# A change to a kernel

A Trainium2 kernel in Tile. Each change is traced through the code before it is run; then its result is given, and at the end why.

## The reference

~~~python
import jax, jax.numpy as jnp
from jax import lax
import numpy as np
D_MODEL = 1024
BATCH = 1
SEQ = 2048
DEPTH = 1
HEAD_DIM = 64
N_HEADS_A = 8
N_KV_A = 2
N_HEADS_B = 8
N_KV_B = 2
WIDTH_A = N_HEADS_A * HEAD_DIM
WIDTH_B = N_HEADS_B * HEAD_DIM
MIX_WIDTH = WIDTH_A + WIDTH_B
Q_BLOCK = 128
WINDOW = 128
GRID_W = 64
ROPE_THETA = 10000.0
EPS = 1e-6
D_FF = ((8 * D_MODEL + 3 * 256 - 1) // (3 * 256)) * 256
IN_COLS = (N_HEADS_A + 2 * N_KV_A + N_HEADS_B + 2 * N_KV_B) * HEAD_DIM
SPLITS = tuple(int(s) for s in np.cumsum([WIDTH_A, N_KV_A * HEAD_DIM, N_KV_A * HEAD_DIM,
                                           WIDTH_B, N_KV_B * HEAD_DIM])[:])
kernel_name = "hybrid_axial_global_windowed_sink_gqa_encoder"
def rms_norm(x, g):
    xf = x.astype(jnp.float32)
    y = xf * lax.rsqrt(jnp.mean(xf * xf, axis=-1, keepdims=True) + EPS)
    return (y * g.astype(jnp.float32)).astype(x.dtype)
def apply_rope(x, ang):
    cos = jnp.cos(ang)[None, :, None, :].astype(x.dtype)
    sin = jnp.sin(ang)[None, :, None, :].astype(x.dtype)
    x1, x2 = jnp.split(x, 2, axis=-1)
    return jnp.concatenate([x1 * cos - x2 * sin, x2 * cos + x1 * sin], axis=-1)
def global_attention(q, k, v):
    B, S, Hq, D = q.shape
    Hkv = k.shape[2]
    G = Hq // Hkv
    nb = S // Q_BLOCK
    qb = q.reshape(B, nb, Q_BLOCK, Hkv, G, D).transpose(1, 0, 2, 3, 4, 5)
    scale = D ** -0.5
    def one_block(qi):
        s = jnp.einsum('bqkgd,bskd->bkgqs', qi, k).astype(jnp.float32) * scale
        p = jax.nn.softmax(s, axis=-1).astype(v.dtype)
        return jnp.einsum('bkgqs,bskd->bqkgd', p, v)
    o = lax.map(one_block, qb)
    return o.transpose(1, 0, 2, 3, 4, 5).reshape(B, S, Hq * D)
def window_attention(q, k, v, sink):
    B, S, Hq, D = q.shape
    Hkv = k.shape[2]
    G = Hq // Hkv
    nb = S // Q_BLOCK
    C = 3 * Q_BLOCK
    qb = q.reshape(B, nb, Q_BLOCK, Hkv, G, D)
    pad = ((0, 0), (Q_BLOCK, Q_BLOCK), (0, 0), (0, 0))
    kp = jnp.pad(k, pad).reshape(B, nb + 2, Q_BLOCK, Hkv, D)
    vp = jnp.pad(v, pad).reshape(B, nb + 2, Q_BLOCK, Hkv, D)
    kb = jnp.concatenate([kp[:, :-2], kp[:, 1:-1], kp[:, 2:]], axis=2)
    vb = jnp.concatenate([vp[:, :-2], vp[:, 1:-1], vp[:, 2:]], axis=2)
    scale = D ** -0.5
    s = jnp.einsum('bnqkgd,bnckd->bnkgqc', qb, kb).astype(jnp.float32) * scale
    blk = jnp.arange(nb)[:, None, None]
    qpos = blk * Q_BLOCK + jnp.arange(Q_BLOCK)[None, :, None]
    kpos = (blk - 1) * Q_BLOCK + jnp.arange(C)[None, None, :]
    valid = (jnp.abs(kpos - qpos) <= WINDOW) & (kpos >= 0) & (kpos < S)
    s = jnp.where(valid[None, :, None, None], s, -jnp.inf)
    sink_l = sink.astype(jnp.float32).reshape(1, 1, Hkv, G, 1, 1)
    m = jnp.maximum(jnp.max(s, axis=-1, keepdims=True), sink_l)
    e = jnp.exp(s - m)
    den = jnp.sum(e, axis=-1, keepdims=True) + jnp.exp(sink_l - m)
    p = (e / den).astype(v.dtype)
    o = jnp.einsum('bnkgqc,bnckd->bnqkgd', p, vb)
    return o.reshape(B, S, Hq * D)
def setup_inputs(seed: int = 0) -> dict:
    key = jax.random.key(seed)
    ks = jax.random.split(key, 16)
    f32 = jnp.float32
    def gain(k, n):
        return 1.0 + 0.05 * jax.random.normal(k, (DEPTH, n), f32)
    def dense(k, fan_in, fan_out):
        return jax.random.normal(k, (DEPTH, fan_in, fan_out), f32) * fan_in ** -0.5
    return {
        "x": jax.random.normal(ks[0], (BATCH, SEQ, D_MODEL), f32),
        "norm_mix_pre": gain(ks[1], D_MODEL),
        "w_in": dense(ks[2], D_MODEL, IN_COLS),
        "q_norm_a": gain(ks[3], HEAD_DIM),
        "k_norm_a": gain(ks[4], HEAD_DIM),
        "sink_b": 0.5 * jax.random.normal(ks[5], (DEPTH, N_HEADS_B), f32),
        "group_norm_a": gain(ks[6], WIDTH_A),
        "group_norm_b": gain(ks[7], WIDTH_B),
        "w_out": dense(ks[8], MIX_WIDTH, D_MODEL),
        "norm_mix_post": gain(ks[9], D_MODEL),
        "norm_ffn_pre": gain(ks[10], D_MODEL),
        "w_gate": dense(ks[11], D_MODEL, D_FF),
        "w_up": dense(ks[12], D_MODEL, D_FF),
        "w_down": dense(ks[13], D_FF, D_MODEL),
        "norm_ffn_post": gain(ks[14], D_MODEL),
    }
def reference(x, norm_mix_pre, w_in, q_norm_a, k_norm_a, sink_b, group_norm_a, group_norm_b,
              w_out, norm_mix_post, norm_ffn_pre, w_gate, w_up, w_down, norm_ffn_post):
    B, S, _ = x.shape
    rows = S // GRID_W
    t = jnp.arange(S, dtype=jnp.float32)
    row = jnp.broadcast_to(jnp.arange(rows, dtype=jnp.float32)[:, None], (rows, GRID_W)).reshape(S)
    col = jnp.broadcast_to(jnp.arange(GRID_W, dtype=jnp.float32)[None, :], (rows, GRID_W)).reshape(S)
    ax_pairs = HEAD_DIM // 4
    freq_ax = ROPE_THETA ** (-jnp.arange(ax_pairs, dtype=jnp.float32) / ax_pairs)
    ang_axial = jnp.concatenate([row[:, None] * freq_ax[None, :], col[:, None] * freq_ax[None, :]], axis=-1)
    n_pairs = HEAD_DIM // 2
    freq_1d = ROPE_THETA ** (-jnp.arange(n_pairs, dtype=jnp.float32) / n_pairs)
    ang_1d = t[:, None] * freq_1d[None, :]
    for l in range(DEPTH):
        h = rms_norm(x, norm_mix_pre[l])
        proj = h @ w_in[l]
        qa, ka, va, qb, kb, vb = jnp.split(proj, SPLITS, axis=-1)
        qa = apply_rope(rms_norm(qa.reshape(B, S, N_HEADS_A, HEAD_DIM), q_norm_a[l]), ang_axial)
        ka = apply_rope(rms_norm(ka.reshape(B, S, N_KV_A, HEAD_DIM), k_norm_a[l]), ang_axial)
        va = va.reshape(B, S, N_KV_A, HEAD_DIM)
        out_a = global_attention(qa, ka, va)
        qb = apply_rope(qb.reshape(B, S, N_HEADS_B, HEAD_DIM), ang_1d)
        kb = apply_rope(kb.reshape(B, S, N_KV_B, HEAD_DIM), ang_1d)
        vb = vb.reshape(B, S, N_KV_B, HEAD_DIM)
        out_b = window_attention(qb, kb, vb, sink_b[l])
        mixed = jnp.concatenate([rms_norm(out_a, group_norm_a[l]),
                                 rms_norm(out_b, group_norm_b[l])], axis=-1) @ w_out[l]
        x = x + rms_norm(mixed, norm_mix_post[l])
        h = rms_norm(x, norm_ffn_pre[l])
        f = (jax.nn.silu(h @ w_gate[l]) * (h @ w_up[l])) @ w_down[l]
        x = x + rms_norm(f, norm_ffn_post[l])
    return x
_drawn_inputs = setup_inputs
def setup_inputs(seed=0):
    import zlib
    import numpy as np
    out = dict(_drawn_inputs(seed))
    spreads = {}
    factors = {'sink_b': 8.0}
    for name, (base, spread) in spreads.items():
        noise = np.random.default_rng([zlib.crc32(name.encode()), seed]).standard_normal(out[name].shape)
        drawn = base * np.exp(spread * noise) if base else spread * noise
        out[name] = __import__('jax').numpy.asarray(drawn.astype(out[name].dtype))
    for name, factor in factors.items():
        out[name] = (out[name] * factor).astype(out[name].dtype)
    return out
~~~

## The kernel

This version passes the check below. Parts that the changes do not touch are left out, as marked.

~~~python
from contextlib import ExitStack
import numpy as np
import concourse.bass as bass
import concourse.tile as tile
from concourse import mybir
from concourse.masks import make_identity
from concourse._compat import with_exitstack
F32 = mybir.dt.float32
F32R = mybir.dt.float32r
AF = mybir.ActivationFunctionType
ALU = mybir.AluOpType
AX = mybir.AxisListType
PSUM = bass.MemoryType.PSUM
DRAM = bass.MemoryType.DRAM
P = 128
S = 2048
D = 1024
NT = S // P
NK = D // P
HD = 64
DFF = 2816
NFF = DFF // P
CH = 512
NCH = S // CH
TPC = CH // P
EPS = 1e-6
SAFE_SCORE = 40.0
AHEAD = 3
LATE = 2
HP = 0
GAP = 400
LAG = AHEAD + LATE + 7
POOL_KT = tuple(k for k in range(NT) if k not in (7, 14, 15))
DVE_HI = ()
PREP_NS = 500
P1W = 18000
MX_NS = 200
TAILW = 18000
KV_NS = 3500
ES_ROW = 96
B0 = 432
BLAG = 2
PB = 2
GU_ORDER = (1, 6, 2, 7, 5, 4, 3)
FX_P = (1, 6)
W_BUFS = 5
WD_BUFS = 18
TAIL = 3
XR = 3
def f32(ap):
    return ap.bitcast(F32)
def r32(ap):
    return ap.bitcast(F32R)
ROWS = (slice(0, HD), slice(HD, P))
def mix(*streams):
    live = [[0.0, total, gen] for total, gen in streams]
    while live:
        s = min(live, key=lambda e: e[0] / e[1])
        try:
            s[0] += next(s[2])
        except StopIteration:
            live.remove(s)
def chain(*gens):
    for g in gens:
        yield from g
class Layer:
    def __init__(self, ctx, tc, ins, out):
# ... lines 68 to 71 left out
        dram = ctx.enter_context(tc.tile_pool(name="dram", bufs=1, space=DRAM))
        def scratch(name, shape, n):
            return [dram.tile(shape, F32, name=f"{name}{i}") for i in range(n)]
# ... lines 75 to 85 left out
        cp = ctx.enter_context(tc.tile_pool(name="const", bufs=1))
        self.sm = ctx.enter_context(tc.tile_pool(name="small", bufs=3))
        self.ident = cp.tile([P, P], F32, name="ident")
        make_identity(nc, self.ident)
        self.z1 = cp.tile([P, P], F32R, name="z1")
        nc.vector.memset(f32(self.z1)[:, 0:HD], 0.0)
        nc.vector.memset(f32(self.z1)[:, HD:P], 1.0)
        self.ones2 = cp.tile([P, 2], F32, name="ones2")
        nc.vector.memset(self.ones2, 1.0)
        self.mhalf = cp.tile([P, 16], F32, name="mhalf")
        nc.vector.memset(self.mhalf, -0.5)
        self.sink_b = cp.tile([P, 8], F32, name="sink_b")
        self.sink_c = cp.tile([8, 1], F32, name="sink_c")
        self.flag = cp.tile([1, 1], mybir.dt.int32, name="flag")
        self.gg = cp.tile([P, 8], F32, name="gg")
        self.gpre = cp.tile([P, NK], F32, name="gpre")
        self.gf = cp.tile([P, NK], F32, name="gf")
    def pool(self, name, bufs=1, side="left", psum=False):
        kw = {"space": PSUM} if psum else {}
        c = ExitStack()
        p = c.enter_context(self.tc.tile_pool(name=name, bufs=bufs, side=side, reuse_waits="tile", **kw))
        return p, c.close
    def load(self, dst, src, eng=None):
        (eng or self.nc.sync).dma_start(out=dst, in_=src)
    def bcast_row(self, dst, src):
        self.load(dst, src.partition_broadcast(P))
    def rsqrt(self, out, ssq, n, w):
        nc = self.nc
        ms = self.sm.tile([P, 16], F32, tag="ms", name="ms")
        nc.vector.tensor_scalar(ms[:, :w], ssq, 1.0 / n, EPS, op0=ALU.mult, op1=ALU.add)
        nc.gpsimd.tensor_tensor(out, ms[:, :w], self.mhalf[:, :w], op=ALU.pow)
    def bank(self, pool, tag, bufs=1):
        return pool.tile([P, 512], F32, tag=tag, bufs=bufs, name=tag)
    def mm_bank(self):
        return self.bank(self.ps, "mm", 3)
    def run(self):
        nc, tc = self.nc, self.tc
        self.ps, close_ps = self.pool("ps", psum=True)
        self.bp, close_b = self.pool("bp", 2)
        ps_p, close_pp = self.pool("ps_p", psum=True, side="right")
        self.ps_p = ps_p
        self.wp, close_wp = self.pool("wp", 2)
        self.wq, close_wq = self.pool("wq", 1, side="right")
        self.load(self.gpre, self.i["norm_mix_pre"].rearrange("(k p) -> p k", p=P))
        self.xts, self.pre, self.nat = {}, {}, {}
# ... lines 131 to 136 left out
        for g in (self.prep(0), self.prep(1)):
            for _ in g:
                pass
        mix((2 * 15552, self.proj((0, 1))), (24000, self.wait(20000, self.prep(2))))
        for t in range(2, NT):
            b = []
            last = t == NT - 1
            if t == 2:
                b += [self.heads(0), self.late_rope(1), self.heads(1)]
            else:
                if t >= 3 and not last:
                    b += [self.battn(t - 3), self.bfin(t - 3)]
                b += [self.heads(t - 1)]
            b += [self.prep(t + 1)] if t + 1 < NT else []
            if not last:
                b += [self.bmax(t - 2)]
            mix((15552, self.proj((t,))), (P1W, chain(*b)))
        close_wq()
        close_pp()
        close_kv = self.open_kv()
        self.load_kv(0)
        b = [self.battn(NT - 4), self.bfin(NT - 4), self.bmax(NT - 3), self.battn(NT - 3), self.bfin(NT - 3),
             self.heads(NT - 1)]
        for _ in chain(*b):
            pass
        close_wp()
        close_a = self.open_a(False)
        tail = chain(self.bmax(NT - 2), self.battn(NT - 2), self.bfin(NT - 2),
                     self.bmax(NT - 1), self.battn(NT - 1), self.bfin(NT - 1))
        mix((TAILW, tail), (36000, self.take(32 + LAG)), (36000, self.rest_kv()))
        close_b()
        self.rest(close_a, close_kv, close_ps)
        reg = nc.values_load(self.flag[0:1, 0:1], min_val=0, max_val=1)
        with tc.If(reg > 0):
            self.general()
    def general(self):
        self.ps, close_ps = self.pool("ps", psum=True)
        close_kv = self.open_kv()
        for q in range(NT // 4):
            self.load_kv(q)
        close_a = self.open_a(True)
        self.shifts()
        for _ in self.take(32 + LAG):
            pass
        self.rest(close_a, close_kv, close_ps)
    def open_a(self, general):
        self.shifted = general
        self.ap, close_a = self.pool("ap", 2, side="right")
        self.ps_a, self.close_pa = self.pool("ps_a", psum=True, side="right")
        self.stream = self.attn()
        self.unit = 0
        return close_a
    def rest(self, close_a, close_kv, close_ps):
        self.op, close_op = self.pool("op", 2)
        self.load_w_out()
        self.ffn_consts(self.op)
        early = {6 + (i * 8) // 8: i for i in range(8)}
        for t in range(1, NT):
            side = [self.outproj(t - 1)]
            if t in early:
                side.append(self.ffn_prep(early[t], lambda: self.op.tile([P, D], F32, tag="xr", bufs=XR, name="xr"),
                                          lambda: self.bank(self.ps_a, "ow")))
            mix((33000, self.take(32 * t + 32 + LAG)), (11300 + 9 * GAP + 8 * PREP_NS * (len(side) - 1), chain(*side)))
        for _ in self.take(1 << 30):
            pass
        close_a()
        close_kv()
        close_ps()
        self.wg = self.i["w_gate"].rearrange("(k p) n -> p k n", p=P)
        self.wu = self.i["w_up"].rearrange("(k p) n -> p k n", p=P)
        self.fx, close_fx = self.pool("fx", side="right")
        self.ps_g, close_g = self.pool("ps_g", psum=True)
        self.ngu = 0
        for _ in self.outproj(NT - 1):
            pass
        close_op()
        self.close_pa()
        self.fl, close_fl = self.pool("fl")
        self.ps_h, close_h = self.pool("ps_h", psum=True, side="right")
        self.ffn_consts(self.fl)
        NJ = NFF // 2
        for c in range(2):
            X = {}
            def sweep(c=c, X=X):
                for j in range(NJ):
                    yield from self.gate_up(c, j, X, j == 0)
            if c == 0:
                prep = chain(*(self.ffn_prep(t, self.st, self.gu_bank) for t in range(8, NT)))
                mix((NJ * 56 * 648, sweep()), (8 * 9 * PREP_NS, self.wait(3000, prep)))
            else:
                for _ in sweep():
                    pass
        close_fl()
        close_fx()
        self.fd, close_fd = self.pool("fd", side="right")
        self.gfp = self.fd.tile([P, D], F32, tag="gfp", bufs=1, name="gfp")
        self.bcast_row(self.gfp, self.i["norm_ffn_post"])
        self.down()
        close_fd()
        close_h()
        close_g()
    def wait(self, ns, gen):
        yield ns
        yield from gen
    def small_consts(self):
        nc = self.nc
        gains = self.sm.tile([1, 2, HD], F32, tag="gains", bufs=1, name="gains")
        big = self.sm.tile([1, 4], F32, tag="big", bufs=1, name="big")
# ... lines 245 to 258 left out
    def b_consts(self):
        nc, bp = self.nc, self.bp
        self.G = self.wp.tile([P, 2, 2, HD], F32, tag="G", bufs=1, name="G")
# ... lines 262 to 266 left out
        self.band = bp.tile([P, 3 * P], F32, tag="band", bufs=1, name="band")
# ... lines 268 to 272 left out
        self.VB = [bp.tile([P, 2, 2, P], F32R, tag=f"VB{r}", bufs=1, name=f"VB{r}") for r in range(self.NR)]
        self.K2B = [bp.tile([HD + 1, 2, P], F32R, tag=f"K2B{r}", bufs=1, name=f"K2B{r}") for r in range(self.NR)]
# ... lines 275 to 278 left out
        self.va = [self.wp.tile([P, 2, 192], F32R, tag=f"va{r}", bufs=1, name=f"va{r}") for r in range(1)]
        self.K2A = [self.wp.tile([HD + 1, 2, P], F32R, tag=f"K2A{r}", bufs=1, name=f"K2A{r}") for r in range(1)]
# ... lines 281 to 284 left out
    def load_w_in(self, k0, k1):
        nc, wp = self.nc, self.wp
        w_in = self.i["w_in"].rearrange("(k p) n -> p k n", p=P)
        if k0 == 0:
            self.w_hi = self.wq.tile([P, NK, 1536], F32R, tag="w_hi", bufs=1, name="w_hi")
            self.w_lo = self.wq.tile([P, NK, 1536], F32R, tag="w_lo", bufs=1, name="w_lo")
        for k in range(k0, k1):
            for n in range(3):
                raw = self.bp.tile([P, 512], F32, tag=("pf", "ph", "pl")[n], bufs=(2, PB, PB)[n], name="wraw")
# ... lines 294 to 307 left out
    def load_x(self, t):
        if t < NT and t not in self.xts:
            if t == 1:
                x_t = self.wp.tile([P, 2, 640], F32, tag="nat", bufs=1, name="x_t")
                x_t = x_t.rearrange("p a b -> p (a b)")[:, 0:D]
            else:
                x_t = self.wp.tile([P, D], F32, tag="x", bufs=1, name="x_t")
            self.load(x_t, self.i["x"][t * P:(t + 1) * P, :])
            self.xts[t] = x_t
    def prep(self, t):
# ... lines 318 to 320 left out
        tab = wp.tile([P, 4, HD], F32, tag="tab", name="tab")
        self.load(tab, self.i["rope"][t * P:(t + 1) * P])
        hl = []
        for h in range(2):
# ... lines 325 to 328 left out
            xh = wp.tile([P, 4, P], F32R, tag="xh", bufs=4, name="xh")
            xl = wp.tile([P, 4, P], F32R, tag="xl", bufs=4, name="xl")
# ... lines 331 to 335 left out
        ssq = sm.tile([P, 1], F32, tag="ssq", name="ssq")
        nc.scalar.activation(x_t, x_t, AF.Square, accum_out=ssq)
        rstd = sm.tile([P, 2], F32, tag="rstd", name="rstd")
        self.rsqrt(rstd[:, 0:1], ssq, D, 1)
        nc.vector.tensor_scalar(rstd[:, 1:2], rstd[:, 0:1], 0.125, None, op0=ALU.mult)
        TA = wp.tile([P, 2, 2, HD], F32, tag="TA", bufs=2, name="TA")
# ... lines 342 to 344 left out
    def proj(self, tiles):
        nc = self.nc
        pq = {}
        for j, t in enumerate(tiles):
            pq[t] = [self.bank(self.ps_p, "pp", 3) if j == 0 else self.mm_bank() for _ in range(3)]
        for k in range(NK):
            for j, (wn, first, last) in enumerate(((0, True, False), (1, False, False), (0, False, True))):
                w = (self.w_hi, self.w_lo)[wn]
                for t in tiles:
                    lhs = self.pre[t][0][k // 4][j // 2][:, k % 4, :]
                    for n in range(3):
                        nc.tensor.matmul(pq[t][n], lhsT=lhs, rhs=w[:, k, n * 512:(n + 1) * 512],
                                         start=(k == 0 and first), stop=(k == NK - 1 and last))
                    yield 648
        for j, t in enumerate(tiles):
            self.evac(t, pq[t])
            if j == 0:
                self.rope(t)
    def evac(self, t, pq):
        nc = self.nc
        rstd = self.pre[t][1]
        nat = self.wp.tile([P, 2, 640], F32, tag="nat", bufs=1, name="nat")
        kv = pq[2].rearrange("p (a b) -> p a b", a=2)
# ... lines 368 to 378 left out
    def late_rope(self, t):
        self.rope(t)
        return
        yield
    def rope(self, t):
# ... lines 384 to 388 left out
        sq = wp.tile([P, 640], F32, tag="rs", bufs=1, name="sq")
        nc.scalar.activation(sq, a, AF.Square)
        ss = sm.tile([P, 10], F32, tag="ss", name="ss")
        nc.vector.tensor_reduce(ss, sq.rearrange("p (h d) -> p h d", d=HD), axis=AX.X, op=ALU.add)
        f = sm.tile([P, 10], F32, tag="f", name="f")
        self.rsqrt(f, ss, HD, 10)
        res = []
        for grp in (1, 0):
# ... lines 397 to 399 left out
            rc = wp.tile([P, 640], F32, tag=f"rc{grp}", bufs=1, name="rc")
            rs = wp.tile([P, 640], F32, tag="rs", bufs=1, name="rs")
# ... lines 402 to 417 left out
    def heads(self, t):
        nc, wp, bp = self.nc, self.wp, self.bp
        ra, rb = self.roped
        RA = wp.tile([P, 2, 512], F32R, tag="RA", bufs=1, name="RA")
        RB = bp.tile([P, 2, 512], F32R, tag="RB", bufs=3, name="RB")
        tk = self.mm_bank()[:, 0:2 * P].rearrange("p (a c) -> p a c", a=2)
        for j, src in ((1, rb), (0, ra)):
            nc.tensor.transpose(out=tk[:, j, :], in_=src[:, 8:10, :].rearrange("p h d -> p (h d)"),
                                identity=self.ident)
        K1A = wp.tile([P, 2, P], F32R, tag="K1A", bufs=1, name="K1A")
        K2A = self.K2A[0]
        k2b = self.K2B[t % self.NR]
        dst = []
        for s in ((t - 4) // 4, t // 4, (t + 4) // 4):
            pos = t - (4 * s - 1)
            if 0 <= s < NT // 4 and 0 <= pos < 6:
                if s not in self.K1B:
                    self.K1B[s] = bp.tile([P, 2, 6 * P], F32R, tag="K1B", bufs=2, name="K1B")
                dst.append(self.K1B[s][:, :, pos * P:(pos + 1) * P])
        for g in range(2):
            for h in range(2):
                for d in dst:
                    nc.scalar.activation(d[ROWS[h], g, :], tk[ROWS[g], 1, :], AF.Copy)
                nc.scalar.activation(K1A[ROWS[h], g, :], tk[ROWS[g], 0, :], AF.Copy)
            nc.vector.tensor_tensor(k2b[0:HD, g, :], tk[ROWS[g], 1, :], f32(dst[0])[ROWS[g], g, :], op=ALU.subtract)
            nc.vector.tensor_tensor(K2A[0:HD, g, :], tk[ROWS[g], 0, :], f32(K1A)[ROWS[g], g, :], op=ALU.subtract)
        self.load(self.K1D[t // 4][t % 4], f32(K1A))
        self.load(self.K2D[t // 4][t % 4], f32(K2A))
        yield 218
        for src, R in ((rb, RB), (ra, RA)):
            tp = self.mm_bank()
            for p in range(4):
                nc.tensor.transpose(out=tp[:, p * P:(p + 1) * P],
                                    in_=src[:, 2 * p:2 * p + 2, :].rearrange("p h d -> p (h d)"), identity=self.ident)
            for g in range(2):
                nc.scalar.activation(R[ROWS[g], g, :], tp[ROWS[g]], AF.Copy)
                nc.vector.tensor_tensor(R[ROWS[1 - g], g, :], tp[ROWS[g]], f32(R)[ROWS[g], g, :], op=ALU.subtract)
            yield 436
        self.load(self.QA[t], f32(RA))
        self.RB[t] = RB
    def kwin(self, t, kb):
        pos = kb - (4 * (t // 4) - 1)
        return self.K1B[t // 4][:, :, pos * P:(pos + 1) * P]
    def bmax(self, t):
        nc, bp, sm = self.nc, self.bp, self.sm
        RB = self.RB[t]
        R2 = bp.tile([ES_ROW + 2, 2, 512], F32R, tag="R2B", bufs=1, name="R2B")
        for g in range(2):
            self.load(f32(R2)[0:HD, g, :], f32(RB)[ROWS[g], g, :])
        self.R2B[t] = R2
        lo = 1 if t == 0 else 0
        hi = 2 if t == NT - 1 else 3
        n = (hi - lo) * P
        s0 = (t % 4 + lo) * P
        seg = self.K1B[t // 4]
        mx = sm.tile([P, 8], F32, tag="mx", name="mx")
        for h in range(8):
            g, p = h // 4, h % 4
            sc = self.mm_bank()
            nc.tensor.matmul(sc[:, 0:n], lhsT=RB[:, g, p * P:(p + 1) * P], rhs=seg[:, g, s0:s0 + n],
                             start=True, stop=True)
            nc.vector.tensor_tensor_reduce(out=sc[:, 0:n], in0=sc[:, 0:n], in1=self.band[:, lo * P:hi * P],
                                           op0=ALU.add, op1=ALU.max, scale=1.0, scalar=-3.0e38,
                                           accum_out=mx[:, h:h + 1])
            yield 163
        nc.vector.tensor_tensor(mx, mx, self.sink_b, op=ALU.max)
        yield MX_NS
        tp = self.mm_bank()
        nc.tensor.transpose(out=tp[0:8, 0:P], in_=mx, identity=self.ident)
        mr = bp.tile([8, P], F32R, tag="mr", bufs=1, name="mr")
        nc.scalar.activation(mr, tp[0:8, 0:P], AF.Copy, scale=-1.0)
        es = bp.tile([8, P], F32, tag="es", bufs=1, name="es")
        nc.scalar.activation(es, f32(mr), AF.Exp, bias=self.sink_c)
        eh = bp.tile([8, 2, P], F32R, tag="eh", bufs=1, name="eh")
        nc.scalar.activation(eh[:, 0, :], es, AF.Copy)
        nc.vector.tensor_tensor(eh[:, 1, :], es, f32(eh)[:, 0, :], op=ALU.subtract)
        self.load(f32(R2)[HD:HD + 1].rearrange("o g (p c) -> o (g p) c", p=4), f32(mr))
        for j in range(2):
            self.load(f32(R2)[ES_ROW + j:ES_ROW + j + 1].rearrange("o g (p c) -> o (g p) c", p=4), f32(eh)[:, j, :])
        yield 109
    def battn(self, t):
        nc, bp = self.nc, self.bp
        RB, R2 = self.RB.pop(t), self.R2B.pop(t)
        kbs = [kb for kb in (t - 1, t, t + 1) if 0 <= kb < NT]
        units = [(g, kb) for g in range(2) for kb in kbs]
        oT = bp.tile([P, 512], F32, tag="oT", bufs=1, name="oT")
        den = bp.tile([P, 512], F32, tag="den", bufs=1, name="den")
        pend, O = {}, {}
        for u in range(len(units) + BLAG):
            if u < len(units):
                g, kb = units[u]
                sc = self.mm_bank()
                nc.tensor.matmul(sc, lhsT=self.kwin(t, kb)[:, g, :], rhs=RB[:, g, :], start=True, stop=False)
                nc.tensor.matmul(sc, lhsT=self.K2B[kb % self.NR][:, g, :], rhs=R2[0:HD + 1, g, :], start=False, stop=True)
                pf = bp.tile([P, 512], F32, tag="pf", bufs=2, name="pf")
                nc.scalar.activation(pf, sc, AF.Exp)
                if kb != t:
                    sg = 1 if kb > t else -1
                    pv = pf.rearrange("p (h c) -> p h c", h=4)
                    nc.gpsimd.affine_select(out=pv, in_=pv, pattern=[[0, 4], [sg, P]], compare_op=ALU.is_ge,
                                            fill=0.0, base=0, channel_multiplier=-sg)
                ph = bp.tile([P, 512], F32R, tag="ph", bufs=PB, name="ph")
                pl = bp.tile([P, 512], F32R, tag="pl", bufs=PB, name="pl")
                nc.scalar.activation(ph, pf, AF.Copy)
                nc.vector.tensor_tensor(pl, pf, f32(ph), op=ALU.subtract)
                pend[u] = ph, pl
                yield 432 if u >= BLAG else B0
            if u >= BLAG:
                g, kb = units[u - BLAG]
                ph, pl = pend.pop(u - BLAG)
                f, l = kb == kbs[0], kb == kbs[-1]
                if f:
                    O[g] = self.bank(self.ps, "oo", 2)
                V = self.VB[kb % self.NR]
                nc.tensor.matmul(O[g], lhsT=V[:, g, 0, :], rhs=ph, start=f, stop=False)
                nc.tensor.matmul(O[g], lhsT=V[:, g, 1, :], rhs=ph, start=False, stop=False)
                nc.tensor.matmul(O[g], lhsT=V[:, g, 0, :], rhs=pl, start=False, stop=False)
                if l:
                    nc.tensor.matmul(O[g], lhsT=self.z1[ES_ROW:ES_ROW + 2, :], rhs=R2[ES_ROW:ES_ROW + 2, g, :],
                                     start=False, stop=True)
                    nc.scalar.activation(den[ROWS[g]], O[g][HD:P], AF.Copy)
                    nc.scalar.activation(oT[ROWS[g]], O[g][0:HD], AF.Copy)
                yield 648
        self.bend = oT, den
    def bfin(self, t):
        oT, den = self.bend
        for j in range(4):
            self.normalize(oT, den, j)
            yield 200
        self.load(self.OB[t], oT)
    def open_kv(self):
        self.kv, close_kv = self.pool("kv", 2, side="right")
        ap = self.kv
        self.K1 = ap.tile([P, NT, 2, P], F32R, tag="K1", bufs=1, name="K1")
        self.K2 = ap.tile([HD + 1, NT, 2, P], F32R, tag="K2", bufs=1, name="K2")
        self.V = ap.tile([P, NT, 2, 192], F32R, tag="V", bufs=1, name="V")
        self.qt, self.fin = {}, {}
        self.nxy, self.ns = 0, 0
        self.load_q(0)
        return close_kv
    def load_kv(self, q):
        ts = slice(4 * q, 4 * q + 4)
        self.load(f32(self.K1)[:, ts], self.K1D[q].rearrange("t p g c -> p t g c"))
        self.load(f32(self.K2)[:, ts], self.K2D[q].rearrange("t p g c -> p t g c"))
        self.load(f32(self.V)[:, ts], self.VD[q].rearrange("t p g c -> p t g c"))
    def rest_kv(self):
        for q in range(1, NT // 4):
            self.load_kv(q)
            yield KV_NS
    def shifts(self):
        nc, ap, sm = self.nc, self.ap, self.sm
        for t in range(NT):
            RA = [ap.tile([P, 512], F32R, tag="pha", bufs=6, name="RAs") for g in range(2)]
            for g in range(2):
                self.load(f32(RA[g]), self.QA[t][:, g, :])
            mx = sm.tile([P, 8, 4], F32, tag="mx4", name="mx4")
            for h in range(8):
                g, p = h // 4, h % 4
                for q in range(4):
                    sc = self.mm_bank()
                    nc.tensor.matmul(sc.rearrange("p (t c) -> p t c", t=4), lhsT=RA[g][:, p * P:(p + 1) * P],
                                     rhs=self.K1[:, 4 * q:4 * q + 4, g, :], start=True, stop=True)
                    nc.vector.tensor_reduce(mx[:, h, q:q + 1], sc, axis=AX.X, op=ALU.max)
            m1 = sm.tile([P, 8], F32, tag="mx", name="m1")
            nc.vector.tensor_reduce(m1, mx, axis=AX.X, op=ALU.max)
            tp = self.mm_bank()
            nc.tensor.transpose(out=tp[0:8, 0:P], in_=m1, identity=self.ident)
            mr = sm.tile([8, P], F32R, tag="mrs", bufs=1, name="mrs")
            nc.scalar.activation(mr, tp[0:8, 0:P], AF.Copy, scale=-1.0)
            self.load(self.SH[t], f32(mr))
        self.load_shift(0)
    def load_q(self, t):
        if t >= NT or t in self.qt:
            return
        R1 = self.kv.tile([P, 2, 512], F32R, tag="R1", name="R1")
        R2 = self.kv.tile([HD + 1, 2, 512], F32R, tag="R2", name="R2")
        self.load(f32(R1), self.QA[t])
        for g in range(2):
            self.load(f32(R2)[0:HD, g, :], self.QA[t][ROWS[g], g, :])
        self.qt[t] = R1, R2
        if t > 0 and self.shifted:
            self.load_shift(t)
    def load_shift(self, t):
        self.load(f32(self.qt[t][1])[HD:HD + 1].rearrange("o g (p c) -> o (g p) c", p=4),
                  self.SH[t].rearrange("(o h) c -> o h c", o=1))
    def s_bank(self, t):
        if t == 0:
            return self.mm_bank()
        self.ns += 1
        return self.bank(self.ps_a, "a1") if self.ns % 4 == 0 else self.mm_bank()
    def xy_banks(self, t):
        if t == 0:
            return [self.bank(self.ps_a, "a1"), self.bank(self.ps_a, "a2")]
        r = []
        for _ in range(2):
            r.append(self.bank(self.ps_a, "a2") if self.nxy % 3 == 2 else self.bank(self.ps, "oo", 2))
            self.nxy += 1
        return r
    def take(self, stop):
        while self.unit < stop:
            try:
                with self.tc.high_priority(offset=HP):
                    c = next(self.stream)
            except StopIteration:
                return
            yield c
    def normalize(self, o, den, j):
        cs = slice(j * P, (j + 1) * P)
        self.nc.vector.reciprocal(den[:, cs], den[:, cs])
        self.nc.vector.tensor_tensor(o[:, cs], o[:, cs], den[:, cs], op=ALU.mult)
    def attn(self):
        nc, ap = self.nc, self.ap
        units = [(t, g, kt) for t in range(NT) for g in range(2) for kt in range(NT)]
        pend, acc, XY, out, later, norm = {}, {}, {}, {}, {}, {}
        for u in range(len(units) + AHEAD + LATE + 6):
            self.unit = u
            if u < len(units):
                t, g, kt = units[u]
                if g == 0 and kt == 8:
                    self.qt.pop(t - 1, None)
                    self.load_q(t + 1)
                R1, R2 = self.qt[t]
                sc = self.s_bank(t)
                nc.tensor.matmul(sc, lhsT=self.K1[:, kt, g, :], rhs=R1[:, g, :], start=True, stop=False)
                n = HD + 1 if self.shifted else HD
                nc.tensor.matmul(sc, lhsT=self.K2[0:n, kt, g, :], rhs=R2[0:n, g, :], start=False, stop=True)
                nc.scalar.activation(sc, sc, AF.Exp)
                ph = ap.tile([P, 512], F32R, tag="pha", bufs=6, name="pha")
                pl = ap.tile([P, 512], F32R, tag="pla", bufs=4, name="pla")
                if kt in DVE_HI:
                    nc.vector.tensor_copy(ph, sc)
                else:
                    nc.scalar.activation(ph, sc, AF.Copy)
                nc.vector.tensor_tensor(pl, sc, f32(ph), op=ALU.subtract)
                if kt in POOL_KT:
                    a = acc.get((t, g))
                    if a is None:
                        acc[t, g] = ph
                    elif a.dtype == F32R:
                        acc[t, g] = ap.tile([P, 512], F32, tag="acc", name="acc")
                        nc.gpsimd.tensor_tensor(acc[t, g], f32(a), f32(ph), op=ALU.add)
                    else:
                        nc.gpsimd.tensor_tensor(a, a, f32(ph), op=ALU.add)
                pend[u] = ph, pl
                yield 432
            if 0 <= u - AHEAD < len(units):
                t, g, kt = units[u - AHEAD]
                ph, pl = pend.pop(u - AHEAD)
                f, l = kt == 0, kt == NT - 1
                if f:
                    XY[t, g] = self.xy_banks(t)
                X, Y = XY[t, g]
                nc.tensor.matmul(X, lhsT=self.V[:, kt, g, 0:P], rhs=ph, start=f, stop=l)
                nc.tensor.matmul(Y, lhsT=self.V[:, kt, g, HD:192], rhs=pl, start=f, stop=False)
                if kt not in POOL_KT:
                    nc.tensor.matmul(Y, lhsT=self.z1, rhs=ph, start=False, stop=False)
                if l:
                    if g == 0:
                        out[t] = (ap.tile([P, 512], F32, tag="oa", bufs=2, name="oa"),
                                  ap.tile([P, 512], F32, tag="dena", bufs=1, name="dena"))
                    oa = out[t][0]
                    nc.scalar.activation(oa[ROWS[g]], X[HD:P], AF.Copy)
                    nc.vector.tensor_tensor(oa[ROWS[g]], X[0:HD], oa[ROWS[g]], op=ALU.add)
                    later[u + LATE] = t, g
                yield 432
            if u in later:
                t, g = later.pop(u)
                oa, den = out[t]
                X, Y = XY.pop((t, g))
                a = acc.pop((t, g))
                ah = ap.tile([P, 512], F32R, tag="aha", bufs=1, name="aha")
                al = ap.tile([P, 512], F32R, tag="ala", bufs=1, name="ala")
                nc.scalar.activation(ah, a, AF.Copy)
                nc.vector.tensor_tensor(al, a, f32(ah), op=ALU.subtract)
                nc.tensor.matmul(Y, lhsT=self.z1, rhs=ah, start=False, stop=False)
                nc.tensor.matmul(Y, lhsT=self.z1, rhs=al, start=False, stop=True)
                nc.scalar.activation(den[ROWS[g]], Y[HD:P], AF.Copy)
                nc.vector.tensor_tensor(oa[ROWS[g]], Y[0:HD], oa[ROWS[g]], op=ALU.add)
                if g == 1:
                    norm[u + 1] = t, oa, den, 0
                yield 432
            if u in norm:
                t, oa, den, j = norm.pop(u)
                self.normalize(oa, den, j)
                if j < 3:
                    norm[u + 1] = t, oa, den, j + 1
                else:
                    self.fin[t] = oa
    def load_w_out(self):
        nc, op = self.nc, self.op
        self.wo_hi = op.tile([P, 8, D], F32R, tag="wo_hi", bufs=1, name="wo_hi")
        self.wo_lo = op.tile([P, 8, D], F32R, tag="wo_lo", bufs=1, name="wo_lo")
        for j in range(8):
            raw = op.tile([P, D], F32, tag="xr", bufs=XR, name="woraw")
            for h in range(2):
                r0 = 512 * (j // 4) + 256 * h + HD * (j % 4)
                self.load(raw[ROWS[h]], self.i["w_out"][r0:r0 + HD])
            nc.scalar.activation(self.wo_hi[:, j], raw, AF.Copy, scale=self.gg[:, j:j + 1])
            nc.vector.scalar_tensor_tensor(self.wo_lo[:, j], raw, self.gg[:, j:j + 1], f32(self.wo_hi[:, j]),
                                           op0=ALU.mult, op1=ALU.subtract)
    def outproj(self, t):
        nc, op, sm = self.nc, self.op, self.sm
        ob = op.tile([P, 512], F32, tag="ob", bufs=1, name="ob")
        self.load(ob, self.OB[t])
        gs = self.bank(self.ps_a, "ow")
        hl = []
        for j, o in ((1, ob), (0, self.fin.pop(t))):
            h_ = op.tile([P, 512], F32R, tag="oh", name="oh")
            l_ = op.tile([P, 512], F32R, tag="ol", name="ol")
# ... lines 727 to 730 left out
            sq = op.tile([P, 512], F32, tag="sqo", bufs=1, name="sqo")
            nc.scalar.activation(sq, o, AF.Square)
            yield GAP
            rd = op.tile([P, P], F32, tag="rd", bufs=1, name="rd")
            nc.vector.tensor_reduce(rd, sq.rearrange("p (h c) -> p c h", h=4), axis=AX.X, op=ALU.add)
            nc.tensor.matmul(gs[:, 2 * j:2 * j + 2], lhsT=rd, rhs=self.ones2, start=True, stop=True)
            hl.append((h_, l_))
            yield 430
        hl = hl[::-1]
        rg = sm.tile([P, 4], F32, tag="rg", name="rg")
        self.rsqrt(rg, gs[:, 0:4], 512, 4)
        mix_ = op.tile([P, D], F32, tag="mix", bufs=1, name="mix")
        for n in range(2):
            cs = slice(n * 512, (n + 1) * 512)
            for j in range(2):
                h_, l_ = hl[j]
                ps = self.bank(self.ps_a, "ow")
                for p in range(4):
                    pc = slice(p * P, (p + 1) * P)
                    k = 4 * j + p
                    nc.tensor.matmul(ps, lhsT=h_[:, pc], rhs=self.wo_hi[:, k, cs], start=(p == 0), stop=False)
                    yield 216
                    nc.tensor.matmul(ps, lhsT=h_[:, pc], rhs=self.wo_lo[:, k, cs], start=False, stop=False)
                    yield 216
                    nc.tensor.matmul(ps, lhsT=l_[:, pc], rhs=self.wo_hi[:, k, cs], start=False, stop=(p == 3))
                    yield 216
                if j == 0:
                    nc.scalar.activation(mix_[:, cs], ps, AF.Copy, scale=rg[:, 0:1])
                else:
                    nc.vector.scalar_tensor_tensor(mix_[:, cs], ps, rg[:, 2:3], mix_[:, cs],
                                                   op0=ALU.mult, op1=ALU.add)
                yield GAP
        self.load(self.MX[t], mix_)
    def ffn_consts(self, pool):
        self.gpost = pool.tile([P, D], F32, tag="gpost", bufs=1, name="gpost")
        self.bcast_row(self.gpost, self.i["norm_mix_post"])
    def ffn_prep(self, t, tile, bank):
# ... lines 768 to 774 left out
        s2 = sm.tile([P, 2], F32, tag="s2", name="s2")
        r2 = sm.tile([P, 2], F32, tag="r2", name="r2")
# ... lines 777 to 805 left out
        T = nc.gpsimd.tensor_tensor
# ... lines 807 to 814 left out
    X_SRC = {1: (0, 0), 2: (0, 1), 3: (1, 0), 7: (1, 1), 6: (1, 2), 5: (1, 3), 4: (1, 4)}
    def x_combo(self, c, p):
        nc = self.nc
        pool = self.fx if p in FX_P else self.fl
        xh = pool.tile([P, 4, CH], F32R, tag=f"xh{p}", bufs=1, name=f"xh{p}")
        xl = pool.tile([P, 4, CH], F32R, tag=f"xl{p}", bufs=1, name=f"xl{p}")
# ... lines 821 to 832 left out
    def st(self):
        return self.fl.tile([P, D], F32, tag="st", bufs=4, name="st")
    def w_load(self, w, j):
        nc, fx = self.nc, self.fx
        raw = fx.tile([P, NK, 2 * P], F32, tag="wraw", bufs=2, name="wraw")
        self.load(raw, w[:, :, 2 * P * j:2 * P * (j + 1)])
        A = {(r, s): raw[:, 4 * s:4 * s + 4, r * P:(r + 1) * P] for r in (0, 1) for s in (0, 1)}
        S = {i: fx.tile([P, 4, P], F32, tag=f"s{i}", bufs=1, name=f"s{i}") for i in range(1, 5)}
        self.sums(nc.gpsimd, S, A[0, 0], A[0, 1], A[1, 0], A[1, 1])
        return {1: A[0, 0], 2: A[0, 1], 3: S[4], 4: A[1, 1], 5: S[1], 6: S[2], 7: S[3]}
    def sums(self, eng, S, a11, a12, a21, a22):
        eng.tensor_tensor(S[1], a21, a22, op=ALU.add)
        eng.tensor_tensor(S[2], S[1], a11, op=ALU.subtract)
        eng.tensor_tensor(S[3], a11, a21, op=ALU.subtract)
        eng.tensor_tensor(S[4], a12, S[2], op=ALU.subtract)
    def gate_up(self, c, j, X, fresh):
        nc, fx = self.nc, self.fx
        gate = {}
        for u, w in enumerate((self.wg, self.wu)):
            ops = self.w_load(w, j)
            o = {}
            def sb(name, bufs):
                return fx.tile([P, CH], F32, tag=f"{name}{u}", bufs=bufs, name=name)
            def done(key, src):
                if u == 0:
                    nc.scalar.activation(o[key], src, AF.Silu)
                    gate[key] = o[key]
                else:
                    eng = nc.vector if key in ("11", "12") else nc.gpsimd
                    eng.tensor_tensor(gate[key], gate[key], src, op=ALU.mult)
            for p in GU_ORDER:
# ... lines 864 to 866 left out
                wh = fx.tile([P, 4, P], F32R, tag="wh", bufs=W_BUFS, name="wh")
                wl = fx.tile([P, 4, P], F32R, tag="wl", bufs=W_BUFS, name="wl")
# ... lines 869 to 899 left out
        S = dict(zip((1, 2, 3, 4), (o["11"], o["12"], o["21"], o["22"])))
# ... lines 901 to 903 left out
    def gu_bank(self):
        self.ngu += 1
        return self.bank(self.ps_g, "gu", 5) if self.ngu % 8 < 5 else self.bank(self.ps_h, "gv", 3)
    NJ = NFF // 2
    B_SRC = {1: (0, 0), 2: (1, 0), 3: (1, 1)}
    def wd_quarter(self, j, r, n):
        st = self.fd.tile([P, CH], F32, tag="wdr", bufs=4, name="wdr")
        f = 2 * j + r
        self.load(st, self.i["w_down"][f * P:(f + 1) * P, n * CH:(n + 1) * CH])
        return st
    def wd_combo(self, p, j):
# ... lines 915 to 917 left out
        elif p == 5:
            src = self.T[j] = fd.tile([P, CH], F32, tag=f"T{j}", bufs=1, name=f"T{j}")
# ... lines 920 to 929 left out
        wh = fd.tile([P, CH], F32R, tag="wdh", bufs=WD_BUFS, name="wdh")
        wl = fd.tile([P, CH], F32R, tag="wdl", bufs=WD_BUFS, name="wdl")
# ... lines 932 to 934 left out
    def a_combo(self, p, c, j):
        nc, fd = self.nc, self.fd
        st = fd.tile([P, CH], F32, tag="ar", bufs=3, name="ar")
        self.load(st, self.AC[c][j][:, p - 1])
        ah = fd.tile([P, CH], F32R, tag="ah", bufs=4, name="ah")
        al = fd.tile([P, CH], F32R, tag="al", bufs=4, name="al")
        nc.scalar.activation(ah, st, AF.Copy)
        nc.vector.tensor_tensor(al, st, f32(ah), op=ALU.subtract)
        return ah, al
    def down_product(self, p, c, W, last=False):
        nc = self.nc
        acc = [self.gu_bank() for _ in range(4)]
# ... lines 947 to 962 left out
    def down(self):
        nc, fd = self.nc, self.fd
        self.T, W = {}, {}
        C = [[fd.tile([P, 4, CH], F32, tag=f"C{c}{i}", bufs=1, name=f"C{c}{i}") for i in range(4)] for c in range(2)]
        V = nc.vector.tensor_tensor
        for p in (1, 5, 6, 7, 4):
# ... lines 969 to 985 left out
            W = {}
# ... lines 987 to 993 left out
        W = {}
# ... lines 995 to 1000 left out
    def finish(self, t, y0, y1):
        nc, fd, sm = self.nc, self.fd, self.sm
        x_t = fd.tile([P, D], F32, tag="x2", bufs=2, name="x2f")
        self.load(x_t, self.X2[t])
        sq = sm.tile([P, 2], F32, tag="fsq", name="fsq")
        s1 = sm.tile([P, 1], F32, tag="fs1", name="fs1")
        r = sm.tile([P, 1], F32, tag="fr", name="fr")
        for n, y in enumerate((y0, y1)):
            junk = fd.tile([P, CH], F32, tag="junk", bufs=1, name="junkf")
# ... lines 1010 to 1018 left out
def encoder_layer(ctx: ExitStack, tc: tile.TileContext, ins, out):
    Layer(ctx, tc, ins, out).run()
_INS = ["x", "norm_mix_pre", "w_in", "q_norm_a", "k_norm_a", "sink_b", "group_norm_a", "group_norm_b", "w_out",
        "norm_mix_post", "norm_ffn_pre", "w_gate", "w_up", "w_down", "norm_ffn_post"]
def rope_tables():
    rows = S // 64
    row = np.repeat(np.arange(rows, dtype=np.float32), 64)
    col = np.tile(np.arange(64, dtype=np.float32), rows)
# ... lines 1027 to 1036 left out
def kernel(**inputs):
# ... lines 1038 to 1045 left out
    for name in _INS + ["rope"]:
        a = arrays[f"in_{name}_dram"]
        args[name] = nc.dram_tensor(f"in_{name}_dram", a.shape, mybir.dt.from_np(a.dtype), kind="ExternalInput").ap()
    out = nc.dram_tensor("out_0_dram", (S, D), F32, kind="ExternalOutput").ap()
# ... lines 1050 to 1054 left out
~~~

## The check

Each version is built for the chip and then run in the instruction-level simulator with its race detector on. The run must end, and the outputs must be finite and agree with the reference within bounds. A version can fail by a data race, a semaphore race, a deadlock, NaN or inf, wrong values, a read of memory that it has not written, or a refusal by the build. The simulator fills memory that was never written with NaN and refuses most reads of bytes that still belong to an earlier tile. Tile gives a tile its slot at its first write; tiles of one tag take their slots in the order in which the code first writes them, while other ready work may be reordered; a deadlock over slots is found when the kernel is built. The race detector takes semaphore waits and drains, with what follows from them, as order. Queue order serves between TensorE's matmuls and transposes, except in the row-tile case below; on another engine it does not order a compute instruction's write after an earlier compute instruction's read, whatever the distance. It also counts as data races, when nothing orders them, two engines on one PSUM bank and 32-partition quadrant, reads included; two matmuls from different row tiles of one tiling mode into one bank and quadrant; and two Pool instructions in which different Q7 cores both read or both write the same 16 partitions, the cores being counted from each operand's start partition. A wait on an engine's compute instruction covers its earlier compute instructions. Most reads of SBUF or PSUM bytes last written under another tensor's name are refused, padding included.

## Change 1, to the kernel above

~~~diff
--- before.py
+++ after.py
@@ -36,6 +36,8 @@
 P1W = 18000
 MX_NS = 200
 TAILW = 18000
+EARLY = 12
+EARLY_NS = 3000
 KV_NS = 3500
 ES_ROW = 96
 B0 = 432
@@ -153,17 +155,17 @@
             mix((15552, self.proj((t,))), (P1W, chain(*b)))
         close_wq()
         close_pp()
-        close_kv = self.open_kv()
+        close_kv = self.open_kv(False)
         self.load_kv(0)
-        b = [self.battn(NT - 4), self.bfin(NT - 4), self.bmax(NT - 3), self.battn(NT - 3), self.bfin(NT - 3),
-             self.heads(NT - 1)]
-        for _ in chain(*b):
-            pass
+        b = chain(self.battn(NT - 4), self.bfin(NT - 4), self.bmax(NT - 3), self.battn(NT - 3),
+                  self.heads(NT - 1), self.bfin(NT - 3))
+        kv = self.rest_kv()
+        mix((24000, b), (24000, self.wait(EARLY_NS, self.take(EARLY))), (24000, kv))
         close_wp()
-        close_a = self.open_a(False)
+        self.ap, close_a = self.pool("ap", 2, side="right")
         tail = chain(self.bmax(NT - 2), self.battn(NT - 2), self.bfin(NT - 2),
                      self.bmax(NT - 1), self.battn(NT - 1), self.bfin(NT - 1))
-        mix((TAILW, tail), (36000, self.take(32 + LAG)), (36000, self.rest_kv()))
+        mix((TAILW, tail), (36000, self.take(32 + LAG)))
         close_b()
         self.rest(close_a, close_kv, close_ps)
         reg = nc.values_load(self.flag[0:1, 0:1], min_val=0, max_val=1)
@@ -171,21 +173,14 @@
             self.general()
     def general(self):
         self.ps, close_ps = self.pool("ps", psum=True)
-        close_kv = self.open_kv()
+        close_kv = self.open_kv(True)
         for q in range(NT // 4):
             self.load_kv(q)
-        close_a = self.open_a(True)
+        self.ap, close_a = self.pool("ap", 2, side="right")
         self.shifts()
         for _ in self.take(32 + LAG):
             pass
         self.rest(close_a, close_kv, close_ps)
-    def open_a(self, general):
-        self.shifted = general
-        self.ap, close_a = self.pool("ap", 2, side="right")
-        self.ps_a, self.close_pa = self.pool("ps_a", psum=True, side="right")
-        self.stream = self.attn()
-        self.unit = 0
-        return close_a
     def rest(self, close_a, close_kv, close_ps):
         self.op, close_op = self.pool("op", 2)
         self.load_w_out()
@@ -545,7 +540,11 @@
             self.normalize(oT, den, j)
             yield 200
         self.load(self.OB[t], oT)
-    def open_kv(self):
+    def open_kv(self, general):
+        self.shifted = general
+        self.ps_a, self.close_pa = self.pool("ps_a", psum=True, side="right")
+        self.stream = self.attn()
+        self.unit = 0
         self.kv, close_kv = self.pool("kv", 2, side="right")
         ap = self.kv
         self.K1 = ap.tile([P, NT, 2, P], F32R, tag="K1", bufs=1, name="K1")
@@ -567,7 +566,7 @@
     def shifts(self):
         nc, ap, sm = self.nc, self.ap, self.sm
         for t in range(NT):
-            RA = [ap.tile([P, 512], F32R, tag="pha", bufs=6, name="RAs") for g in range(2)]
+            RA = [self.kv.tile([P, 512], F32R, tag="pha", bufs=6, name="RAs") for g in range(2)]
             for g in range(2):
                 self.load(f32(RA[g]), self.QA[t][:, g, :])
             mx = sm.tile([P, 8, 4], F32, tag="mx4", name="mx4")
@@ -601,9 +600,9 @@
         self.load(f32(self.qt[t][1])[HD:HD + 1].rearrange("o g (p c) -> o (g p) c", p=4),
                   self.SH[t].rearrange("(o h) c -> o h c", o=1))
     def s_bank(self, t):
+        self.ns += 1
         if t == 0:
-            return self.mm_bank()
-        self.ns += 1
+            return self.bank(self.ps_a, "ow") if self.ns % 2 == 0 else self.mm_bank()
         return self.bank(self.ps_a, "a1") if self.ns % 4 == 0 else self.mm_bank()
     def xy_banks(self, t):
         if t == 0:
@@ -626,7 +625,7 @@
         self.nc.vector.reciprocal(den[:, cs], den[:, cs])
         self.nc.vector.tensor_tensor(o[:, cs], o[:, cs], den[:, cs], op=ALU.mult)
     def attn(self):
-        nc, ap = self.nc, self.ap
+        nc = self.nc
         units = [(t, g, kt) for t in range(NT) for g in range(2) for kt in range(NT)]
         pend, acc, XY, out, later, norm = {}, {}, {}, {}, {}, {}
         for u in range(len(units) + AHEAD + LATE + 6):
@@ -642,8 +641,8 @@
                 n = HD + 1 if self.shifted else HD
                 nc.tensor.matmul(sc, lhsT=self.K2[0:n, kt, g, :], rhs=R2[0:n, g, :], start=False, stop=True)
                 nc.scalar.activation(sc, sc, AF.Exp)
-                ph = ap.tile([P, 512], F32R, tag="pha", bufs=6, name="pha")
-                pl = ap.tile([P, 512], F32R, tag="pla", bufs=4, name="pla")
+                ph = self.kv.tile([P, 512], F32R, tag="pha", bufs=6, name="pha")
+                pl = self.kv.tile([P, 512], F32R, tag="pla", bufs=4, name="pla")
                 if kt in DVE_HI:
                     nc.vector.tensor_copy(ph, sc)
                 else:
@@ -654,7 +653,7 @@
                     if a is None:
                         acc[t, g] = ph
                     elif a.dtype == F32R:
-                        acc[t, g] = ap.tile([P, 512], F32, tag="acc", name="acc")
+                        acc[t, g] = self.kv.tile([P, 512], F32, tag="acc", name="acc")
                         nc.gpsimd.tensor_tensor(acc[t, g], f32(a), f32(ph), op=ALU.add)
                     else:
                         nc.gpsimd.tensor_tensor(a, a, f32(ph), op=ALU.add)
@@ -673,8 +672,8 @@
                     nc.tensor.matmul(Y, lhsT=self.z1, rhs=ph, start=False, stop=False)
                 if l:
                     if g == 0:
-                        out[t] = (ap.tile([P, 512], F32, tag="oa", bufs=2, name="oa"),
-                                  ap.tile([P, 512], F32, tag="dena", bufs=1, name="dena"))
+                        out[t] = (self.ap.tile([P, 512], F32, tag="oa", bufs=2, name="oa"),
+                                  self.ap.tile([P, 512], F32, tag="dena", bufs=1, name="dena"))
                     oa = out[t][0]
                     nc.scalar.activation(oa[ROWS[g]], X[HD:P], AF.Copy)
                     nc.vector.tensor_tensor(oa[ROWS[g]], X[0:HD], oa[ROWS[g]], op=ALU.add)
@@ -685,8 +684,8 @@
                 oa, den = out[t]
                 X, Y = XY.pop((t, g))
                 a = acc.pop((t, g))
-                ah = ap.tile([P, 512], F32R, tag="aha", bufs=1, name="aha")
-                al = ap.tile([P, 512], F32R, tag="ala", bufs=1, name="ala")
+                ah = self.ap.tile([P, 512], F32R, tag="aha", bufs=1, name="aha")
+                al = self.ap.tile([P, 512], F32R, tag="ala", bufs=1, name="ala")
                 nc.scalar.activation(ah, a, AF.Copy)
                 nc.vector.tensor_tensor(al, a, f32(ah), op=ALU.subtract)
                 nc.tensor.matmul(Y, lhsT=self.z1, rhs=ah, start=False, stop=False)
~~~

### Trace

1. The diff, hunk by hunk.
 - Constants: `EARLY = 12` and `EARLY_NS = 3000` are added.
 - `run`: `open_kv(False)`. The serial chain becomes a three-stream `mix` of `b`, `take(EARLY)` and `rest_kv()`. `heads(NT - 1)` moves before `bfin(NT - 3)`. `ap` opens after `close_wp()`, and `rest_kv` leaves the tail mix.
 - `general`: `open_kv(True)`, with `ap` opened inline. `open_a` is removed.
 - `open_kv`: it sets `shifted`, `ps_a`, `stream` and `unit` before opening `kv`.
 - `shifts`: tag `pha` now comes from `kv`.
 - `s_bank`: at t = 0 it alternates `ow` of `ps_a` with `mm`, and `ns` counts from the first unit.
 - `attn`: `pha`, `pla`, `acc` come from `kv`. `oa`, `dena`, `aha`, `ala` come from `self.ap`, looked up late.

2. PSUM when `ps_a` opens. `ps` holds `mm` 3 + `oo` 2 = 5 banks. `ps_p` held `pp` 3 and `close_pp()` runs first. `ps_a` holds `a1`, `a2`, `ow` = 3. The sum is 8 banks, so it fits.

3. SBUF while `wp` and `bp` are still open. The new occupant of the right side is `kv`, in bytes per partition:
 - K1 16·2·128·4 = 16384; K2 16384; V 16·2·192·4 = 24576.
 - R1 2·4096 = 8192; R2 8192.
 - pha 6·2048 = 12288; pla 4·2048 = 8192; acc 2·2048 = 4096.
 The total is 98304. `wq`, closed just before, held `w_hi` and `w_lo`, each 8·1536·4 = 49152, together 98304. The same bytes stood beside the same `wp` and `bp` during projection, so the growth is exactly covered. Later, `kv` + `ap` have the old sum.

4. Does the early attention touch `self.ap` before it exists? The first use is at `if l:` with kt = 15, so u − 3 = 15 and u = 18. `take(12)` stops once `self.unit` is 12. `self.ap` is set before the tail mix resumes the generator, and `nc = self.nc` is the only local captured. This closes.

5. Pool nesting. On the right side `wq` closes, `kv` opens, then `ap`; `close_a()` precedes `close_kv()`. On the left, `wp` lies above `bp` and closes first. In PSUM, `ps_a` on the right still closes with `self.close_pa()`, after `ps` on the left. The order is proper.

6. `ow` as a score bank at t = 0. Each score tile is written by two matmuls, exponentiated in place, copied to `ph`, and read by the subtract, all before the unit's yield. The one `ow` slot is free for the next even `ns`. `gs` and `ps` of `outproj` come only in `rest`, after `take(32 + LAG)` has passed u = 31. No cycle arises.

7. `heads(15)` before `bfin(13)`. `battn` leaves `self.bend = oT, den`, and `heads` writes neither. Its `RB` tile is the third live one at most (14, 15, with 13 popped). `battn(13)` reads blocks 12, 13, 14 before `heads(15)` runs. The move is harmless by itself.

8. Now the moved loads: does every byte that `rest_kv` reads have a writer earlier in the code's order? `load_kv(q)` reads `self.K1D[q].rearrange("t p g c -> p t g c")`, `K2D[q]` and `VD[q]`, all four t of the quarter. The printed writer of K1D is `self.load(self.K1D[t // 4][t % 4], f32(K1A))` in `heads(t)`, and K2D likewise. For q = 3 that includes `K1D[3][3]`, written by `heads(15)`. The VD writer is in unprinted lines.

9. Position of `heads(15)` in stream `b`, from the yields.
 - `battn(12)`: 6 units and BLAG 2 give u = 0..7. Score yields are 6·432 = 2592, output yields 6·648 = 3888, together 6480.
 - `bfin(12)`: 4·200 = 800, reaching 7280.
 - `bmax(13)`: 8·163 + 200 + 109 = 1613, reaching 8893.
 - `battn(13)`: 6480, reaching 15373.
 - `heads(15)` starts only when `b` resumes at 15373.

10. Position of the loads. All three totals in `mix` are 24000, so the smallest accumulated value runs.
 - First trip: `b` goes to 432, the early stream only waits and goes to 3000, and `kv` issues `load_kv(1)` and goes to 3500.
 - Middle: once the others pass 3500, `load_kv(2)` is issued and `kv` stands at 7000.
 - Last: once `b` and `take` pass 7000, `load_kv(3)` is issued and `kv` stands at 10500. At that time `b` is near 7000, finishing `battn(12)` or in `bfin(12)`.
 `b` cannot reach 15373 while `kv` stands at 7000. The `load_kv(3)` instructions are therefore always traced before `heads(15)` exists.

11. Do dependencies repair this? They follow the traced order of accesses. The read of `K1D[3][3]` sees no earlier writer, and the later store from `heads(15)` becomes a write after a read. It is held behind the load, the wrong way round. The former code ran `heads(NT - 1)` to its end before the tail mix that contained `rest_kv`; that program order was what supplied the dependency. No second load of quarter 3 follows on this path.

12. Could the other early loads be wrong too? `load_kv(1)` and `load_kv(2)` cover tiles 4..11, whose `heads` ran in the main loop. `take` at u = 4 needs quarter 1, issued at 0. At u = 8 it needs quarter 2, issued at 3500: the early stream starts at 3000 and by u = 8 has yielded more than 8·432. `load_q(1)` at u = 8 reads `QA[1]`, long written. Only tile 15 of quarter 3 is missing.

13. How it shows. `K1D[3][3]` and `K2D[3][3]` are kernel scratch in DRAM that no printed line fills beforehand. The DMA reads never-written bytes; if that read were let through, NaN would reach `self.K1[:, 15]` and the scores of every query tile at kt = 15. The read itself comes first.

14. `general()` loads all quarters after every `heads`, so it has no such gap. It is also later than the fault.

15. Weighing. Space, banks, tags and late lookup hold. The one fault is certain on every schedule, because it is fixed by the tracing order: `load_kv(3)` is issued at stream time 7000 and `heads(15)` at 15373. The forecast is a read of DRAM scratch that was never written, with NaN downstream as the alternative label.

Verdict before the run: it reads memory that it has not written, or goes out of bounds (chance of passing: 4 in 100).

### Result

The version produced NaN or inf.

~~~text
NonfiniteError: K1D3_76 has 32768 nan elements, 25%
~~~

## Trying a fix

Steps 8 to 11 already found it: `load_kv(3)` is traced before `heads(15)`. The message's `K1D3_76` is the quarter-3 K1 scratch; one tile of its four holds 128·2·128 = 32768 elements, exactly the 25% reported, tile 15.

~~~diff
--- before.py
+++ after.py
@@ -37,5 +37,5 @@
 MX_NS = 200
 TAILW = 18000
-EARLY = 12
+EARLY = 11
 EARLY_NS = 3000
 KV_NS = 3500
@@ -162,4 +162,5 @@
         kv = self.rest_kv()
         mix((24000, b), (24000, self.wait(EARLY_NS, self.take(EARLY))), (24000, kv))
+        self.load_kv(NT // 4 - 1)
         close_wp()
         self.ap, close_a = self.pool("ap", 2, side="right")
@@ -561,5 +562,5 @@
         self.load(f32(self.V)[:, ts], self.VD[q].rearrange("t p g c -> p t g c"))
     def rest_kv(self):
-        for q in range(1, NT // 4):
+        for q in range(1, NT // 4 - 1):
             self.load_kv(q)
             yield KV_NS
~~~

Quarter 3 is now loaded once, after `heads(15)`. `take(12)` would still trace the score of kt = 12 before stopping, because `unit` becomes 12 inside that step; with 11 the last early score is kt = 11, in quarter 2. No tile or byte is added. The remaining risk is a second fault that the NaN hid, in slots or banks of the early attention, or a V store in left-out lines that is likely already done. Chance of passing: 85 in 100.

The patched version passed the check.

The pass confirms that loading quarter 3 behind `heads(15)` cures the fault; the patched version was not run on a chip. No order beyond the data's need is added. The quarter-3 load is traced after the early mix instead of within it, and one early unit is given up. `EARLY = 11` follows from `take`, but no run tested it alone. V rested on left-out lines. The printed lines show no other place to mend.

## Why change 1 failed

Program order decides the case: Tile orders a read only after writers that it has already traced, so a load from DRAM scratch has to follow the store of each tile in its slice.

The old code ran `heads(NT - 1)` to its end before the mix with `rest_kv`, and that order protected the load.

A chip would be harmed: key block 15 would be loaded from stale DRAM and used by every query tile.

The trace in hindsight. The forecast was right on the cause; the message reports it as NaN, which step 13 had expected downstream of the unwritten read. Steps 8 to 11 decided it and hold, as do the 98304 bytes of step 3. Step 12 stops at u = 8 and does not mention that `take(12)` also runs unit 12's score, which needs quarter 3 (issued at 7000, unit 12 at 12072). The patched version settles that the SBUF and PSUM layout, the late `self.ap` and the `ow` score bank pass the check. VD's writer rested on left-out lines; the message names only the K1 scratch.

To carry over. When a load from DRAM scratch moves into interleaved generators, sum the yields to find where it is traced and confirm that the store of every tile in its slice is traced earlier.
